# A change to a kernel

A Trainium2 kernel in Tile. Each change is traced through the code before it is run; then its result is given, and at the end why.

## The inputs

From the reference program:

~~~python
D_MODEL = 2048
BATCH = 1
SEQ = 256
DEPTH = 1
HEAD_DIM = 64
A_Q_HEADS = 12
A_KV_HEADS = 4
A_GROUP = A_Q_HEADS // A_KV_HEADS
WINDOW = 128
BLOCK = 128
B_HEADS = 12
C_HEADS = 4
C_HEAD_DIM = 128
MEM_TOKENS = 256
N_BRANCHES = 3
A_WIDTH = A_Q_HEADS * HEAD_DIM
A_KV_WIDTH = A_KV_HEADS * HEAD_DIM
B_WIDTH = B_HEADS * HEAD_DIM
C_WIDTH = C_HEADS * C_HEAD_DIM
EPS = 1e-6
NEG = -1e30
IN_SIZES = (A_WIDTH, A_KV_WIDTH, A_KV_WIDTH, A_WIDTH,
            B_WIDTH, B_WIDTH, B_WIDTH, B_WIDTH, B_HEADS,
            C_WIDTH, C_WIDTH,
            N_BRANCHES * D_MODEL)
IN_WIDTH = sum(IN_SIZES)
IN_OFFSETS = tuple(int(o) for o in np.cumsum(IN_SIZES)[:-1])
N_MEM = 256
CONV_WIDTH = D_MODEL // 2
CONV_K = 3
HG_HEADS = 8
HG_KEY_DIM = 128
HG_VAL_DIM = D_MODEL // 2 // HG_HEADS
HG_FWIDTH = HG_HEADS * HG_KEY_DIM
HG_VWIDTH = HG_HEADS * HG_VAL_DIM
HG_CHUNK = 64
LOG_TINY = 1e-30
MEM_HEADS = 4
MEM_HEAD_DIM = D_MODEL // 2 // MEM_HEADS
BRANCH_WIDTH = D_MODEL // 2
def setup_inputs(seed=0):
    out = dict(first_inputs(seed))
    for name, value in second_inputs(seed + 1).items():
        if name != "x":
            out[name + "_2"] = value
    return out
def setup_inputs(seed=0):
    import zlib
    import numpy as np
    out = dict(_drawn_inputs(seed))
    spreads = {}
    factors = {'norm_gain': 6.48,
     'mem_norm_gain': 8.0,
     'q_gain_a': 8.0,
     'k_gain_a': 8.0,
     'sinks_a': 54.904,
     'q_gain_b': 8.0,
     'k_gain_b': 8.0,
     'q_gain_c': 8.0,
     'k_gain_c': 8.0,
     'hg_norm_w_2': 200.0,
     'norm_mix_post_2': 104.276,
     'norm_mem_2': 200.0,
     'norm_ffn_pre_2': 77.742,
     'norm_ffn_post_2': 165.503,
     'conv_ffn_b_2': 200.0,
     'conv_mix_w_2': 4.508,
     'norm_mix_pre_2': 8.0,
     'mem_2': 2.878,
     'w_mem_kv_2': 2.872}
    for name, (base, spread) in spreads.items():
        noise = np.random.default_rng([zlib.crc32(name.encode()), seed]).standard_normal(out[name].shape)
        drawn = base * np.exp(spread * noise) if base else spread * noise
        out[name] = __import__('jax').numpy.asarray(drawn.astype(out[name].dtype))
    for name, factor in factors.items():
        out[name] = (out[name] * factor).astype(out[name].dtype)
    return out
~~~

## The kernel

This version passes the check below. Parts that the changes do not touch are left out, as marked.

~~~python
from contextlib import ExitStack
import concourse.bass as bass
import concourse.tile as tile
from concourse import mybir
from concourse._compat import with_exitstack
from concourse.masks import make_identity
F32 = mybir.dt.float32
F32R = mybir.dt.float32r
BF16 = mybir.dt.bfloat16
I8 = mybir.dt.int8
U8 = mybir.dt.uint8
AF = mybir.ActivationFunctionType
ALU = mybir.AluOpType
AX = mybir.AxisListType
P = 128
S = 256
D = 2048
NP = 8
KP = 4
UC = 256
EPS = 1e-6
NEG = -1e30
FFN = 5632
LN2_60 = 41.58883083359672
TWO_60 = float(2 ** 60)
class Kern:
    TAGS = {"h": 16, "m": 16, "ya": 8, "yb": 8, "ym": 8, "z": 8, "w": 5, "s": 3, "pt": 2, "e": 4}
    BANKS = {"u": 3, "m": 1, "a": 2, "b": 1, "o": 1}
    BOOST = 1500
    def __init__(self, ctx, tc):
        self.tc = tc
        self.nc = tc.nc
        pool = lambda name, **kw: ctx.enter_context(tc.tile_pool(name=name, bufs=1, **kw))
        self.cp = pool("const")
        self.wp = pool("weights")
        self.hp = pool("acts")
        self.pp = pool("psum", space=bass.MemoryType.PSUM)
        self.n = 0
        self.now = 0
        self.jobs = []
        self.exps = True
    def const(self, shape, dt=F32, name="c"):
        self.n += 1
        return self.cp.tile(shape, dt, name=f"{name}{self.n}", tag=f"{name}{self.n}")
    def t(self, tag, dt=F32, shape=None):
        self.n += 1
        return self.hp.tile(shape or [P, 2, S], dt, name=f"{tag}{self.n}", tag=tag,
                            bufs=self.TAGS[tag])
    def of(self, tag):
        return lambda dt=F32: self.t(tag, dt)
    def w(self):
        return self.t("w")
    def e(self, shape=None):
        return self.t("e", shape=shape or [P, S])
    def small(self, cols, name="sm", bufs=6, p=P):
        self.n += 1
        return self.hp.tile([p, cols], F32, name=f"{name}{self.n}", tag=name, bufs=bufs)
    def stat(self):
        return self.small(2, "st", 12)
    def ps(self, tag, shape=None):
        self.n += 1
        return self.pp.tile(shape or [P, 2, S], F32, name=f"{tag}{self.n}", tag=tag,
                            bufs=self.BANKS[tag])
    def first(self):
        return self.tc.high_priority(offset=self.BOOST)
    def exp_ln(self):
        self.tc.keep_in_program_order(
            self.nc.scalar.preload_act_table_set("natural_log_exp_and_others"))
    def sigmoid(self, out, x):
        with self.first():
            self.nc.scalar.activation(out, x, AF.Sigmoid)
            if self.jobs or self.exps:
                self.exp_ln()
    def start(self, gen, delay=0):
        job = [self.now + delay, gen]
        self.jobs.append(job)
        if delay == 0:
            self.step(job)
        return job
    def step(self, job):
        while True:
            try:
                wait = next(job[1])
            except StopIteration:
                self.jobs.remove(job)
                return
            if wait:
                job[0] = self.now + wait
                return
    def tick(self):
        self.now += 1
        for job in list(self.jobs):
            if job[0] <= self.now:
                self.step(job)
    def finish(self, jobs=None):
        while any(j in self.jobs for j in (list(self.jobs) if jobs is None else jobs)):
            self.tick()
    def piece(self, srcs, nk, cols):
        nc = self.nc
        self.n += 1
        raw = self.wp.tile([P, KP, UC], F32, name=f"raw{self.n}", tag="raw", bufs=4)[:, :nk, :cols]
        wh = self.wp.tile([P, KP, UC], F32R, name=f"wh{self.n}", tag="wh", bufs=4)[:, :nk, :cols]
        wl = self.wp.tile([P, KP, UC], F32R, name=f"wl{self.n}", tag="wl", bufs=4)[:, :nk, :cols]
        with self.first():
            for c0, src in srcs:
                n = src.shape[2]
                nc.sync.dma_start(out=raw[:, :, c0:c0 + n], in_=src)
            nc.scalar.copy(wh, raw)
            nc.vector.tensor_tensor(wl, raw, wh.bitcast(F32), op=ALU.subtract)
        return wh, wl
    def unit(self, W, kt, c0, acts, tok=False, perm=None, cols=UC, before=None):
        nc = self.nc
        ps = self.ps("u")
        first, made = True, 0
        for k0 in range(0, kt, KP):
            nk = min(KP, kt - k0)
            if perm is None:
                srcs = [(0, W[:, k0:k0 + nk, c0:c0 + cols])]
            else:
                srcs = [(d, W[:, k0:k0 + nk, s:s + n]) for d, s, n in perm]
            wh, wl = self.piece(srcs, nk, cols)
            order = [(m, j) for m in range(2 if cols > P else 1) for j in range(nk)]
            if before is not None:
                order.sort(key=lambda mj: mj[1] // 2)
            for m, j in order:
                kk = k0 + j
                if before is not None and m == 0 and j % 2 == 0:
                    while made < min(kk // 2 + 2, kt // 2):
                        before(made)
                        made += 1
                xh = acts[kk // 2][0][:, kk % 2, :]
                xl = acts[kk // 2][1][:, kk % 2, :]
                last = k0 + nk == kt and (m, j) == order[-1]
                if tok:
                    out = ps[:, m, :cols]
                    ts = slice(m * P, (m + 1) * P)
                    ops = ((xh[:, ts], wh[:, j, :]), (xh[:, ts], wl[:, j, :]),
                           (xl[:, ts], wh[:, j, :]))
                else:
                    n = min(P, cols)
                    out = ps[:n, m, :]
                    ms = slice(m * P, m * P + n)
                    ops = ((wh[:, j, ms], xh), (wh[:, j, ms], xl), (wl[:, j, ms], xh))
                for i, (a, b) in enumerate(ops):
                    nc.tensor.matmul(out, lhsT=a, rhs=b, start=first, stop=last and i == 2,
                                     skip_group_check=True)
                    first = False
            if k0 + nk < kt:
                self.tick()
        return ps
    def split(self, src, alloc):
        hi, lo = alloc(F32R), alloc(F32R)
        with self.first():
            self.nc.scalar.copy(hi, src)
            self.nc.vector.tensor_tensor(lo, src, hi.bitcast(F32), op=ALU.subtract)
        return hi, lo
    def rsqrt(self, out, ms):
        t = self.stat() if out.shape[-1] <= 4 else self.t("w", shape=list(out.shape))
        self.nc.scalar.activation(out, ms, AF.Ln, bias=self.eps[:out.shape[0]])
        self.nc.vector.tensor_scalar(t, ms, EPS, None, op0=ALU.add)
        self.rsqrt_end(out, t)
    def rsqrt_end(self, out, t):
        nc = self.nc
        nc.scalar.activation(out, out, AF.Exp, scale=-0.5)
        nc.vector.tensor_tensor(t, t, out, op=ALU.mult)
        nc.vector.scalar_tensor_tensor(t, t, -0.5, out, op0=ALU.mult, op1=ALU.mult)
        nc.vector.scalar_tensor_tensor(out, t, 1.5, out, op0=ALU.add, op1=ALU.mult)
    def rs_of(self, ss):
        nc = self.nc
        with self.first():
            ms, rs = self.stat(), self.small(2, "rs", 6)
            nc.vector.tensor_reduce(ms, ss.rearrange("p (t c) -> p t c", t=2), axis=AX.X,
                                    op=ALU.add)
            nc.scalar.activation(rs, ms, AF.Ln, bias=self.eps, scale=1.0 / D)
            nc.vector.tensor_scalar(ms, ms, 1.0 / D, EPS, op0=ALU.mult, op1=ALU.add)
            self.rsqrt_end(rs, ms)
        return rs
    def squares(self, ss, x, c):
        for t in range(2):
            self.n += 1
            junk = self.hp.tile([P, UC], BF16, name=f"junk{self.n}", tag="junk", bufs=1)
            self.nc.scalar.activation(junk, x[:, t, :], AF.Square,
                                      accum_out=ss[:, t * NP + c:t * NP + c + 1])
    def sums(self):
        return self.small(2 * NP, "ss", 3)
    def load_rows(self, src, alloc, eng):
        nat = []
        for c in range(NP):
            x = alloc()
            eng.dma_start(out=x, in_=src[:, :, c * UC:(c + 1) * UC])
            nat.append(x)
        return nat
    def turned(self, x, c, gain, alloc):
        nc = self.nc
        tp = self.ps("boaa"[c % 4])
        for f in range(2):
            for t in range(2):
                nc.tensor.transpose(tp[:, f, t * P:(t + 1) * P], x[:, t, f * P:(f + 1) * P],
                                    self.ident)
        hi, lo = alloc(F32R), alloc(F32R)
        with self.first():
            for f in range(2):
                gc = gain[:, 2 * c + f:2 * c + f + 1]
                nc.scalar.mul(hi[:, f, :], tp[:, f, :], gc)
                nc.vector.scalar_tensor_tensor(lo[:, f, :], tp[:, f, :], gc,
                                               hi[:, f, :].bitcast(F32), op0=ALU.mult,
                                               op1=ALU.subtract)
        return hi, lo
    def normed(self, nat, rs, gain, allocs, out):
        for c, x in enumerate(nat):
            for t in range(2):
                self.nc.vector.tensor_scalar(x[:, t, :], x[:, t, :], rs[:, t:t + 1], None,
                                             op0=ALU.mult)
            yield 1
            out.append(self.turned(x, c, gain, allocs[c % len(allocs)]))
    def spread(self, rs, RS):
        nc = self.nc
        ps = self.ps("m", [P, S])
        for t in range(2):
            dg = self.e([P, P])
            nc.vector.tensor_scalar(dg, self.ident, rs[:, t:t + 1], None, op0=ALU.mult)
            nc.tensor.matmul(ps[:, t * P:(t + 1) * P], lhsT=self.ones, rhs=dg, start=True,
                             stop=True)
        nc.vector.tensor_copy(RS, ps)
    def head_norm(self, ps, ones, gain, tag, scale=None):
        nc = self.nc
        out = self.t(tag)
        def job():
            src = ps
            if scale is not None:
                src = self.w()
                nc.vector.tensor_tensor(src, ps, scale, op=ALU.mult)
            with self.first():
                sq = self.w()
                nc.scalar.activation(sq, src, AF.Square)
            yield 2
            ms = self.ps("m")
            nc.tensor.matmul(ms.rearrange("p a b -> p (a b)"), lhsT=ones,
                             rhs=sq.rearrange("p a b -> p (a b)"), start=True, stop=True)
            with self.first():
                r = self.w()
                self.rsqrt(r, ms)
                nc.vector.scalar_tensor_tensor(out, src, gain, r, op0=ALU.mult, op1=ALU.mult)
        self.start(job())
        self.tick()
        return out
    def gated(self, out_ps, sz, hi, lo):
        nc = self.nc
        y = self.e(list(sz.shape))
        nc.vector.tensor_tensor(y, out_ps, sz, op=ALU.mult)
        nc.scalar.copy(hi, y)
        nc.vector.tensor_tensor(lo, y, hi.bitcast(F32), op=ALU.subtract)
    def silu(self, ps, tag):
        nc = self.nc
        out = self.t(tag)
        with self.first():
            sg = self.w()
            self.sigmoid(sg, ps)
            nc.vector.tensor_tensor(out, ps, sg, op=ALU.mult)
        self.tick()
        return out
    def copied(self, ps, tag, scale=None):
        out = self.t(tag)
        with self.first():
            if scale is None:
                self.nc.scalar.copy(out, ps)
            elif isinstance(scale, float):
                self.nc.scalar.mul(out, ps, scale)
            else:
                for t in range(2):
                    self.nc.scalar.mul(out[:, t, :], ps[:, t, :], scale[:, t:t + 1])
        self.tick()
        return out
    def windowed_pt(self, s):
        nc = self.nc
        tp = self.ps("b", [P, 3 * P])
        for i in range(3):
            nc.tensor.transpose(tp[:, i * P:(i + 1) * P], s[:, i * P:(i + 1) * P], self.ident)
        pt = self.t("pt", shape=[P, 3 * P])
        nc.vector.tensor_copy(pt, tp)
        return pt
    def softmax(self, sc):
# ... lines 283 to 295 left out
    def full_pt(self, p):
        nc = self.nc
        tp = self.ps("b")
        for k in range(2):
            for t in range(2):
                nc.tensor.transpose(tp[:, k, t * P:(t + 1) * P], p[:, t, k * P:(k + 1) * P],
                                    self.ident)
        pt = self.t("pt")
        nc.vector.tensor_copy(pt, tp)
        return pt
@with_exitstack
def body(ctx, tc, ins, out, dbg=None):
    nc = tc.nc
    K = Kern(ctx, tc)
    ctx.enter_context(tc.manual_schedule(engines={mybir.EngineType.PE}))
    a = ins
    col = lambda t, i: t[:, i:i + 1]
    kview = lambda w: w.rearrange("(k p) n -> p k n", p=P)
    tok = lambda v: v[0].rearrange("(t p) d -> p t d", p=P)
    rows = lambda v: v.rearrange("o (r c) -> (o r) c", c=P)
    rows3 = lambda v: v.rearrange("o j (r c) -> (o j r) c", c=P)
    nc.scalar.preload_act_table_set("natural_log_exp_and_others")
    K.eps = K.const([P, 1], name="eps")
    nc.vector.memset(K.eps, EPS)
    K.ident = K.const([P, P], name="ident")
    with tc.high_priority():
        make_identity(nc, K.ident)
    def columns(parts, name, eng, bank="b"):
        raw = K.e([P, P])
        n = 0
        for src in parts:
            nr, w = src.shape
            for i in range(P // w):
                eng.dma_start(out=raw[n:n + nr, i * w:(i + 1) * w], in_=src)
            n += nr
        tp = K.ps(bank, [P, P])
        nc.tensor.transpose(tp[:, :n], raw[:n, :], K.ident[:n, :n])
        res = K.const([P, n], name=name)
        nc.vector.tensor_copy(res, tp[:, :n])
        return res
    g_mem = columns([rows(a["mem_norm_gain"])], "v0", nc.sync)
    ones = K.ones = K.const([P, P], name="ones")
    nc.vector.memset(ones, 1.0)
    ones_h = K.const([P, P], name="onesh")
    nc.vector.memset(ones_h, 1.0 / P)
    ones_b = K.const([P, P], name="onesb")
    nc.vector.memset(ones_b, 0.0)
    for i in range(2):
        nc.vector.memset(ones_b[i * 64:(i + 1) * 64, i * 64:(i + 1) * 64], 1.0 / 64)
    w_in = kview(a["w_in"][0])
    wm = kview(a["w_mem_kv"][0])
    mem = K.load_rows(tok(a["mem"]), K.of("ya"), nc.scalar)
    memh = []
    ss = K.sums()
    def turn_mem(c):
        memh.append(K.turned(mem[c], c, g_mem, K.of("m")))
        K.squares(ss, mem[c], c)
    mk_ps = [K.unit(wm, 16, 0, memh, before=turn_mem)]
    rs_mem = K.rs_of(ss)
    RSm = K.small(S, "RS", 1)
    xn = K.load_rows(tok(a["x"]), K.of("ym"), nc.sync)
    v1 = columns([rows(a["norm_gain"]), rows(a["norm_mix_pre_2"]), rows(a["norm_mem_2"]),
                  rows(a["norm_ffn_pre_2"]), rows(a["hg_lower_bounds_2"]), rows(a["hg_norm_w_2"]),
                  a["q_gain_a"], a["k_gain_a"], a["q_gain_b"], a["k_gain_b"], a["q_gain_c"],
                  a["k_gain_c"], rows3(a["conv_mix_w_2"])], "v1", nc.gpsimd)
    g_x, g_mix, g_mem2, g_ffn = [v1[:, 16 * i:16 * i + 16] for i in range(4)]
    lbT, hgw, hgain, conv_mix = v1[:, 64:72], v1[:, 72:80], v1[:, 80:86], v1[:, 86:110]
    ssx = K.sums()
    for c in range(NP):
        K.squares(ssx, xn[c], c)
    rs_x = K.rs_of(ssx)
    K.spread(rs_mem, RSm)
    RSb = RSm.unsqueeze(1).broadcast_to([P, 2, S])
    hx = []
    x_job = K.start(K.normed(xn, rs_x, g_x, [K.of("h")], hx), 1)
    mk = [K.head_norm(mk_ps[0], ones_h, col(hgain, 5), "ym", RSb)]
    mk.append(K.head_norm(K.unit(wm, 16, UC, memh), ones_h, col(hgain, 5), "ym", RSb))
    mv = [K.copied(K.unit(wm, 16, 512 + c * UC, memh, tok=True), "ym", rs_mem) for c in range(2)]
    K.finish([x_job])
    hg_q = K.const([P, 3], name="hgq")
    for i, f in enumerate((0.125, 0.125, float(P ** -0.5))):
        nc.vector.tensor_scalar(col(hg_q, i), col(hgain, 2 * i), f, None, op0=ALU.mult)
    sinks = K.const([P, 12], name="sink")
    nc.gpsimd.dma_start(out=sinks, in_=a["sinks_a"][0].partition_broadcast(P))
    bfor = K.const([12, 1], name="bfor")
    nc.gpsimd.dma_start(out=bfor, in_=a["b_forget"].rearrange("o h -> h o"))
    cw = a["conv_ffn_w_2"]
    v2 = columns([rows(cw[:, 0, :]), rows(cw[:, 1, :])], "v2", nc.gpsimd)
    v3 = columns([rows(cw[:, 2, :]), rows(a["conv_ffn_b_2"])], "v3", nc.gpsimd)
    yh = {}
    def causal_probs(s, nm, dx):
        den = K.stat()
        for t, sl in ((0, slice(0, P)), (1, slice(P, 3 * P))):
            nc.scalar.activation(s[:, sl], s[:, sl], AF.Exp, bias=nm[:, t:t + 1],
                                 accum_out=den[:, t:t + 1])
        if dx is not None:
            e = K.stat()
            nc.scalar.activation(e, nm, AF.Exp, bias=dx)
            nc.vector.tensor_tensor(den, den, e, op=ALU.add)
        r = K.stat()
        nc.vector.reciprocal(r, den)
        for t, sl in ((0, slice(0, P)), (1, slice(P, 3 * P))):
            nc.vector.tensor_scalar(s[:, sl], s[:, sl], r[:, t:t + 1], None, op0=ALU.mult)
    def causal_pv(h, pt, pv, vpad):
        nc.tensor.matmul(pv, lhsT=vpad[:, 0, :], rhs=pt[:, :S], start=h % 2 == 0, stop=False,
                         skip_group_check=True)
        nc.tensor.matmul(pv[:, P:], lhsT=vpad[:, 1, :], rhs=pt[:, S:], start=False,
                         stop=h % 2 == 1, skip_group_check=True)
    def scores(sc, q, k):
        nc.tensor.matmul(sc[:, :P], lhsT=q[:, :P], rhs=k[:, :P], start=True, stop=True)
        nc.tensor.matmul(sc[:, P:], lhsT=q[:, P:], rhs=k, start=True, stop=True)
    def gate_y(pv, u, sz, name):
        if u % 2 == 0:
            yh.setdefault(name, []).append((K.t("y" + name, F32R), K.t("y" + name, F32R)))
        hi, lo = yh[name][-1]
        K.gated(pv, sz[u // 2][:, u % 2, :], hi[:, u % 2, :], lo[:, u % 2, :])
    vpads = []
    for i in range(2):
        t = K.t("yb", shape=[P, 2, 2, P])
        nc.gpsimd.memset(t, 0.0)
        vpads += [t[:, 0], t[:, 1]]
    def pad_v(h, src, c0):
        half = h % 2
        t = vpads[(h // 2 % 2) * 2 + half]
        nc.gpsimd.tensor_copy(t[:, :, half * 64:half * 64 + 64], src[:, :, c0:c0 + 64])
        return t
    OB = 2048
    ps = K.unit(w_in, 16, 5120, hx, cols=12)
    z = K.e([12, S])
    nc.scalar.activation(z, ps[:12, 0, :], AF.Identity, bias=bfor)
    def neg_log1p_exp(out, x):
        nc.scalar.activation(out, x, AF.Exp, scale=-1.0)
        nc.scalar.activation(out, out, AF.Ln, bias=1.0)
    az = K.e([12, S])
    nc.vector.scalar_tensor_tensor(az, z, -1.0, z, op0=ALU.mult, op1=ALU.max)
    neg_log1p_exp(az, az)
    lf = K.e([12, S])
    nc.vector.scalar_tensor_tensor(lf, z, 0.0, az, op0=ALU.min, op1=ALU.subtract)
    cum = K.e([12, S])
    one12 = K.e([12, S])
    nc.vector.memset(one12, 1.0)
    nc.vector.tensor_tensor_scan(cum, one12, lf, 0.0, op0=ALU.mult, op1=ALU.add)
    cT = K.const([P, 2, 12], name="cT")
    scratch = tc.dram_tile([12, S], F32, name="cum_scratch")
    nc.gpsimd.dma_start(out=scratch, in_=cum)
    def turn_cum():
        yield 4
        cT_ps = K.ps("b", [P, 2, 12])
        for t in range(2):
            nc.tensor.transpose(cT_ps[:, t, :], cum[:, t * P:(t + 1) * P], K.ident[:12, :12])
        nc.vector.tensor_copy(cT, cT_ps)
    K.start(turn_cum())
    qb, kb, vb, zb = [], [], [], []
    for c in range(3):
        qb.append(K.head_norm(K.unit(w_in, 16, OB + c * UC, hx), ones_b, col(hg_q, 1), "m"))
        kb.append(K.head_norm(K.unit(w_in, 16, OB + 768 + c * UC, hx), ones_b, col(hgain, 3), "m"))
        vb.append(K.copied(K.unit(w_in, 16, OB + 1536 + c * UC, hx, tok=True), "m"))
    pvs = {}
    def head_b(h):
        u = h // 2
        cb = K.e()
        nc.gpsimd.dma_start(out=cb, in_=scratch[h].partition_broadcast(P))
        vp = pad_v(h, vb[h // 4], (h % 4) * 64)
        yield 1
        sl = slice(h % 2 * 64, h % 2 * 64 + 64)
        sc = K.ps("a", [P, 3 * P])
        scores(sc, qb[u // 2][sl, u % 2, :], kb[u // 2][sl, u % 2, :])
        s = K.t("s", shape=[P, 3 * P])
        nc.vector.scalar_tensor_tensor(s[:, :P], sc[:, :P], cT[:, 0, h:h + 1], cb[:, :P],
                                       op0=ALU.add, op1=ALU.subtract)
        nc.vector.scalar_tensor_tensor(s[:, P:], sc[:, P:], cT[:, 1, h:h + 1], cb,
                                       op0=ALU.add, op1=ALU.subtract)
        for b in (0, 2):
            nc.gpsimd.affine_select(out=s[:, b * P:(b + 1) * P], in_=s[:, b * P:(b + 1) * P],
                                    pattern=[[-1, P]], compare_op=ALU.is_ge, fill=NEG, base=0,
                                    channel_multiplier=1)
# ... lines 472 to 474 left out
        causal_probs(s, nm, None)
        yield PROBS
        pt = K.windowed_pt(s)
        yield 2
        if h % 2 == 0:
            pvs["b"] = K.ps("o", [P, S])
# ... lines 481 to 483 left out
    PROBS = 4
    for c in range(3):
        zb.append(K.silu(K.unit(w_in, 16, OB + 2304 + c * UC, hx), "z"))
        if c == 0:
            jobs_b = [K.start(head_b(h), 1 + 2 * h) for h in range(12)]
    tiles = [(6 * (t // 3) + t % 3, 6 * (t // 3) + t % 3 + 3) for t in range(6)]
    where = {}
    qa = []
    for c in range(3):
        perm = []
        for m in range(2):
            for i in range(2):
                hd = tiles[2 * c + m][i]
                where[hd] = (c, m, i)
                perm.append((m * P + i * 64, hd * 64, 64))
        qa.append(K.head_norm(K.unit(w_in, 16, 0, hx, perm=perm), ones_b, col(hg_q, 0), "m"))
    ka = K.head_norm(K.unit(w_in, 16, 768, hx), ones_b, col(hgain, 1), "m")
    va = K.copied(K.unit(w_in, 16, 1024, hx, tok=True), "m")
    K.finish(jobs_b)
    rel = K.t("ya", shape=[P, 2, P])
    nc.gpsimd.iota(rel, pattern=[[-P, 2], [-1, P]], base=P, channel_multiplier=1,
                   allow_small_or_imprecise_dtypes=True)
    def head_a(h):
# ... lines 507 to 510 left out
        bias = K.e([P, 2, P])
        nc.gpsimd.tensor_scalar(bias, rel, -slope, None, op0=ALU.mult)
        nc.gpsimd.affine_select(out=bias[:, 0, :], in_=bias[:, 0, :], pattern=[[1, P]],
                                compare_op=ALU.is_gt, fill=NEG, base=0, channel_multiplier=-1)
        nc.gpsimd.affine_select(out=bias[:, 1, :], in_=bias[:, 1, :], pattern=[[-1, P]],
                                compare_op=ALU.is_ge, fill=NEG, base=0, channel_multiplier=1)
        vp = pad_v(h, va, kv * 64)
        yield 1
        sl = slice(half * 64, half * 64 + 64)
        sc = K.ps("a", [P, 3 * P])
        scores(sc, qa[c][sl, m, :], ka[sl, kv // 2, :])
        s = K.t("s", shape=[P, 3 * P])
        mx = K.stat()
        nc.vector.tensor_tensor(s[:, :P], sc[:, :P], bias[:, 1, :], op=ALU.add)
# ... lines 525 to 530 left out
        causal_probs(s, nm, sinks[:, h:h + 1])
        yield PROBS
        pt = K.windowed_pt(s)
        yield 2
        if h % 2 == 0:
            pvs["a"] = K.ps("o", [P, S])
# ... lines 537 to 539 left out
    def head_c(h):
        q, k = qc[h // 2][:, h % 2, :], mk[h // 2][:, h % 2, :]
        sc = K.ps("a")
        for t in range(2):
            nc.tensor.matmul(sc[:, t, :], lhsT=q[:, t * P:(t + 1) * P], rhs=k, start=True,
                             stop=True)
        p = K.softmax(sc)
        yield PROBS
        pt = K.full_pt(p)
        yield 2
        pv = K.ps("o", [P, S])
        for kt in range(2):
            nc.tensor.matmul(pv, lhsT=mv[h // 2][:, kt, (h % 2) * P:(h % 2 + 1) * P],
                             rhs=pt[:, kt, :], start=kt == 0, stop=kt == 1)
        gate_y(pv, h, zc, "m")
    za = []
    for c in range(3):
        za.append(K.silu(K.unit(w_in, 16, 1280 + c * UC, hx), "z"))
        if c == 0:
            jobs = [K.start(head_a(h), 1 + 2 * h) for h in range(12)]
    qc = [K.head_norm(K.unit(w_in, 16, 5132 + c * UC, hx), ones_h, col(hg_q, 2), "m")
          for c in range(2)]
    zc = [K.silu(K.unit(w_in, 16, 5644 + c * UC, hx), "z") for c in range(2)]
    left = max([j[0] for j in K.jobs] + [K.now]) - K.now
    jobs += [K.start(head_c(h), left + 1 + 2 * h) for h in range(4)]
    def merge(gates, branches, hx, jobs):
        merged = []
        def gate(i, c):
            W, c0 = gates[i]
            g = K.unit(W, 16, c0 + c * UC, hx)
            sg = K.w()
            K.sigmoid(sg, g)
            K.tick()
            return sg
        K.exps = False
        for c in range(NP):
            acc = None
            if c == 0:
                sgs = [gate(i, c) for i in range(3)]
                K.finish(jobs)
            for i, (Wb, kt, ys) in enumerate(branches):
                sg = sgs[i] if c == 0 else gate(i, c)
                u = K.unit(Wb, kt, c * UC, ys())
                with K.first():
                    if acc is None:
                        acc = K.w()
                        nc.vector.tensor_tensor(acc, u, sg, op=ALU.mult)
                    else:
                        nc.vector.tensor_tensor(sg, u, sg, op=ALU.mult)
                        nc.vector.tensor_tensor(acc, acc, sg, op=ALU.add)
                K.tick()
            merged.append(K.split(acc, K.of("m")))
        K.exps = True
        K.exp_ln()
        return merged
    merged = merge([(w_in, 6156 + D * i) for i in range(3)],
                   [(kview(a["w_branch_a"][0]), 6, lambda: yh["a"]),
                    (kview(a["w_branch_b"][0]), 6, lambda: yh["b"]),
                    (kview(a["w_branch_c"][0]), 4, lambda: yh["m"])], hx, jobs)
    taps = [v2[:, :44], v2[:, 44:], v3[:, :44]]
    conv_b = v3[:, 44:]
    nat = K.load_rows(tok(a["mem_2"]), K.of("h"), nc.scalar)
    ss = K.sums()
    for c in range(NP):
        K.squares(ss, nat[c], c)
    mem2h = []
    mem_job = K.start(K.normed(nat, K.rs_of(ss), g_mem2, [K.of("ya"), K.of("ym")], mem2h), 8)
    wo = kview(a["w_out"][0])
    x1 = tc.dram_tile([P, 2, D], F32, name="x1_scratch")
    ss = K.sums()
    nat = []
    for c in range(NP):
        cs = slice(c * UC, (c + 1) * UC)
        xr = K.w()
        nc.scalar.dma_start(out=xr, in_=tok(a["x"])[:, :, cs])
        ps = K.unit(wo, 16, c * UC, merged, tok=True)
        y = K.t("yb")
        with K.first():
            nc.vector.tensor_tensor(y, ps, xr, op=ALU.add)
        nc.gpsimd.dma_start(out=x1[:, :, cs], in_=y)
        K.squares(ss, y, c)
        nat.append(y)
        K.tick()
    K.finish([mem_job])
    w2 = kview(a["w_in_2"][0])
    wm2 = kview(a["w_mem_kv_2"][0])
    hx = []
    x_job = K.start(K.normed(nat, K.rs_of(ss), g_mix, [K.of("h")], hx), 6)
    mk2 = [K.copied(K.unit(wm2, 16, c * UC, mem2h), "m") for c in range(4)]
    mv2 = [K.copied(K.unit(wm2, 16, 1024 + c * UC, mem2h, tok=True), "m") for c in range(4)]
    K.finish([x_job])
    lb = K.const([P, 8], name="lb")
    t0 = K.const([P, 8], name="lbt")
    nc.vector.tensor_tensor(t0, lbT, lbT, op=ALU.subtract)
    nc.scalar.activation(t0, t0, AF.Exp)
    nc.vector.reciprocal(lb, t0)
    nc.vector.tensor_tensor(t0, t0, lb, op=ALU.mult)
    nc.vector.tensor_tensor(lb, t0, t0, op=ALU.subtract)
    nc.vector.tensor_scalar(lb, lb, 0.0, 1.0, op0=ALU.max, op1=ALU.min)
    oml = K.const([P, 8], name="oml")
    nc.vector.tensor_scalar(oml, lb, -1.0, 1.0, op0=ALU.mult, op1=ALU.add)
    llb = K.const([P, 8], name="llb")
    nc.vector.tensor_scalar(llb, lb, 1e-30, None, op0=ALU.add)
    nc.scalar.activation(llb, llb, AF.Ln, scale=TWO_60)
    nc.vector.tensor_scalar(llb, llb, LN2_60, None, op0=ALU.subtract)
    l1m = K.const([P, 8], name="l1m")
    nc.vector.tensor_scalar(l1m, oml, 2.0 ** -63, None, op0=ALU.max)
    nc.scalar.activation(l1m, l1m, AF.Ln)
# ... lines 648 to 650 left out
    for L in levels[1:] + (0,):
        m8 = K.const([P, P], I8, name="mask")
        nc.gpsimd.memset(mt, 1.0)
        if L == 0:
# ... lines 655 to 677 left out
    OF, OQ, OV, OG = 4096, 3072, 5120, 6144
    def forget(f_ps, c):
        az, ls, lf = K.w(), K.w(), K.w()
        kk, b = K.t("z"), K.t("z")
# ... lines 682 to 684 left out
        nc.vector.tensor_tensor(kk, ls, f_ps, op=ALU.subtract)
# ... lines 686 to 700 left out
    def hgrn(c, b, q, kk, v, sgate, hi, lo):
        for j in range(2):
# ... lines 703 to 711 left out
            def scaled(i):
                L = levels[i]
# ... lines 714 to 740 left out
            def level(i):
                L = levels[i]
# ... lines 743 to 795 left out
        hi, lo = K.t("yb", F32R), K.t("yb", F32R)
        yb2.append((hi, lo))
        last = max([j[0] for j in hg_jobs if j in K.jobs] + [K.now]) - K.now
# ... lines 799 to 801 left out
    def chain(gen):
        running.append(gen)
        while running[0] is not gen:
            yield 1
        yield from gen
        running.pop(0)
    def conv3(src, dst, taps, bias):
        if bias is None:
            nc.scalar.mul(dst, src, taps[2])
        else:
            nc.scalar.activation(dst, src, AF.Identity, scale=taps[2], bias=bias)
        for d, w in ((1, taps[1]), (2, taps[0])):
            nc.vector.scalar_tensor_tensor(dst[:, d:], src[:, :S - d], w, dst[:, d:],
                                           op0=ALU.mult, op1=ALU.add)
# ... lines 816 to 862 left out
    merged = merge([(w2, 8192 + D * i) for i in range(3)],
                   [(kview(wb2[0]), 8, lambda: ya2), (kview(wb2[1]), 8, lambda: yb2),
                    (kview(wb2[2]), 8, lambda: ym2)], hx, jobs)
    def post_gain(src, cs):
        t = K.e()
        nc.gpsimd.dma_start(out=t, in_=src[0, cs].partition_broadcast(P))
        return t.unsqueeze(1).broadcast_to([P, 2, UC])
    wo2 = kview(a["w_out_2"][0])
    K.exp_ln()
    ss = K.sums()
# ... lines 873 to 879 left out
        ps = K.unit(wo2, 16, c * UC, merged, tok=True)
# ... lines 881 to 887 left out
    ss = K.sums()
    hx = []
    def residual(c):
        y = mix[c]
        with K.first():
            for t in range(2):
                nc.vector.scalar_tensor_tensor(y[:, t, :], y[:, t, :], rs[:, t:t + 1],
                                               x1r[c][:, t, :], op0=ALU.mult, op1=ALU.add)
        hx.append(K.turned(y, c, g_ffn, K.of("h")))
        K.squares(ss, y, c)
        nc.gpsimd.dma_start(out=x2[:, :, c * UC:(c + 1) * UC], in_=y)
    wu = kview(a["w_ffn_up_2"][0])
    RS = K.small(S, "RS", 1)
    RSb = RS.unsqueeze(1).broadcast_to([P, 2, S])
# ... lines 902 to 926 left out
    ss = K.sums()
# ... lines 928 to 932 left out
        ps = K.unit(wd, FFN // P, c * UC, act, tok=True)
# ... lines 934 to 945 left out
_INS = ["x", "mem", "norm_gain", "mem_norm_gain", "w_in", "b_forget", "q_gain_a", "k_gain_a",
# ... lines 947 to 951 left out
def kernel(**inputs):
# ... lines 953 to 957 left out
    for name in _INS:
        arr = _np.ascontiguousarray(inputs[name])
        arrays[f"in_{name}"] = arr
        args[name] = nc.dram_tensor(f"in_{name}", arr.shape, F32, kind="ExternalInput").ap()
    out = nc.dram_tensor("out_0", (1, S, D), F32, kind="ExternalOutput").ap()
# ... lines 963 to 967 left out
~~~

## The check

Each version is built for the chip and then run in the instruction-level simulator with its race detector on. The run must end, and the outputs must be finite and agree with the reference within bounds. A version can fail by a data race, a semaphore race, a deadlock, NaN or inf, wrong values, a read of memory that it has not written, or a refusal by the build. The simulator fills memory that was never written with NaN and refuses most reads of bytes that still belong to an earlier tile. Tile gives a tile its slot at its first write; tiles of one tag take their slots in the order in which the code first writes them, while other ready work may be reordered; a deadlock over slots is found when the kernel is built. The race detector takes semaphore waits and drains, with what follows from them, as order. Queue order serves between TensorE's matmuls and transposes, except in the row-tile case below; on another engine it does not order a compute instruction's write after an earlier compute instruction's read, whatever the distance. It also counts as data races, when nothing orders them, two engines on one PSUM bank and 32-partition quadrant, reads included; two matmuls from different row tiles of one tiling mode into one bank and quadrant; and two Pool instructions in which different Q7 cores both read or both write the same 16 partitions, the cores being counted from each operand's start partition. A wait on an engine's compute instruction covers its earlier compute instructions. Most reads of SBUF or PSUM bytes last written under another tensor's name are refused, padding included.

## Change 1, to the kernel above

~~~diff
--- before.py
+++ after.py
@@ -1,4 +1,4 @@
-from contextlib import ExitStack
+from contextlib import ExitStack, contextmanager
 import concourse.bass as bass
 import concourse.tile as tile
 from concourse import mybir
@@ -61,11 +61,23 @@
         self.n += 1
         return self.pp.tile(shape or [P, 2, S], F32, name=f"{tag}{self.n}", tag=tag,
                             bufs=self.BANKS[tag])
-    def first(self):
-        return self.tc.high_priority(offset=self.BOOST)
+    def first(self, boost=1):
+        return self.tc.high_priority(offset=boost * self.BOOST)
     def exp_ln(self):
         self.tc.keep_in_program_order(
             self.nc.scalar.preload_act_table_set("natural_log_exp_and_others"))
+    @contextmanager
+    def in_order(self, engines):
+        traced = self.nc.cur_bb.bb.instructions
+        n = len(traced)
+        yield
+        for eng in engines:
+            mine = [i for i in traced[n:] if i.engine == eng]
+            for a, b in zip(mine, mine[1:]):
+                self.tc.add_manual_dep(
+                    b, a.name,
+                    mybir.DependencyInfo(mybir.DependencyClass.NoSync, mybir.DependencyReason.DATA),
+                    reason="in_order")
     def sigmoid(self, out, x):
         with self.first():
             self.nc.scalar.activation(out, x, AF.Sigmoid)
@@ -108,10 +120,11 @@
             nc.scalar.copy(wh, raw)
             nc.vector.tensor_tensor(wl, raw, wh.bitcast(F32), op=ALU.subtract)
         return wh, wl
-    def unit(self, W, kt, c0, acts, tok=False, perm=None, cols=UC, before=None):
+    def unit(self, W, kt, c0, acts, tok=False, perm=None, cols=UC, before=None,
+             ahead=2):
         nc = self.nc
         ps = self.ps("u")
-        first, made = True, 0
+        first, made = True, len(acts)
         for k0 in range(0, kt, KP):
             nk = min(KP, kt - k0)
             if perm is None:
@@ -119,30 +132,26 @@
             else:
                 srcs = [(d, W[:, k0:k0 + nk, s:s + n]) for d, s, n in perm]
             wh, wl = self.piece(srcs, nk, cols)
-            order = [(m, j) for m in range(2 if cols > P else 1) for j in range(nk)]
-            if before is not None:
-                order.sort(key=lambda mj: mj[1] // 2)
-            for m, j in order:
-                kk = k0 + j
-                if before is not None and m == 0 and j % 2 == 0:
-                    while made < min(kk // 2 + 2, kt // 2):
+            step = nk if before is None else 2
+            for j0 in range(0, nk, step):
+                js = range(j0, min(nk, j0 + step))
+                if before is not None:
+                    while made < min((k0 + j0) // 2 + ahead, kt // 2):
                         before(made)
                         made += 1
-                xh = acts[kk // 2][0][:, kk % 2, :]
-                xl = acts[kk // 2][1][:, kk % 2, :]
-                last = k0 + nk == kt and (m, j) == order[-1]
-                if tok:
-                    out = ps[:, m, :cols]
-                    ts = slice(m * P, (m + 1) * P)
-                    ops = ((xh[:, ts], wh[:, j, :]), (xh[:, ts], wl[:, j, :]),
-                           (xl[:, ts], wh[:, j, :]))
-                else:
-                    n = min(P, cols)
-                    out = ps[:n, m, :]
-                    ms = slice(m * P, m * P + n)
-                    ops = ((wh[:, j, ms], xh), (wh[:, j, ms], xl), (wl[:, j, ms], xh))
-                for i, (a, b) in enumerate(ops):
-                    nc.tensor.matmul(out, lhsT=a, rhs=b, start=first, stop=last and i == 2,
+                order = [(m, j, part) for low in range(2) for m in range(2 if cols > P else 1)
+                         for j in js for part in ((2,) if low else (0, 1))]
+                for m, j, part in order:
+                    kk = k0 + j
+                    x = acts[kk // 2][part == 1][:, kk % 2, :]
+                    w = wl if part == 2 else wh
+                    if tok:
+                        out, a, b = ps[:, m, :cols], x[:, m * P:(m + 1) * P], w[:, j, :]
+                    else:
+                        n = min(P, cols)
+                        out, a, b = ps[:n, m, :], w[:, j, m * P:m * P + n], x
+                    nc.tensor.matmul(out, lhsT=a, rhs=b, start=first,
+                                     stop=kk == kt - 1 and (m, j, part) == order[-1],
                                      skip_group_check=True)
                     first = False
             if k0 + nk < kt:
@@ -178,7 +187,7 @@
     def squares(self, ss, x, c):
         for t in range(2):
             self.n += 1
-            junk = self.hp.tile([P, UC], BF16, name=f"junk{self.n}", tag="junk", bufs=1)
+            junk = self.hp.tile([P, UC], BF16, name=f"junk{self.n}", tag="junk", bufs=2)
             self.nc.scalar.activation(junk, x[:, t, :], AF.Square,
                                       accum_out=ss[:, t * NP + c:t * NP + c + 1])
     def sums(self):
@@ -190,7 +199,7 @@
             eng.dma_start(out=x, in_=src[:, :, c * UC:(c + 1) * UC])
             nat.append(x)
         return nat
-    def turned(self, x, c, gain, alloc):
+    def turned(self, x, c, gain, alloc, boost=1):
         nc = self.nc
         tp = self.ps("boaa"[c % 4])
         for f in range(2):
@@ -198,11 +207,12 @@
                 nc.tensor.transpose(tp[:, f, t * P:(t + 1) * P], x[:, t, f * P:(f + 1) * P],
                                     self.ident)
         hi, lo = alloc(F32R), alloc(F32R)
-        with self.first():
+        with self.first(boost):
+            gcs = [gain[:, 2 * c + f:2 * c + f + 1] for f in range(2)]
             for f in range(2):
-                gc = gain[:, 2 * c + f:2 * c + f + 1]
-                nc.scalar.mul(hi[:, f, :], tp[:, f, :], gc)
-                nc.vector.scalar_tensor_tensor(lo[:, f, :], tp[:, f, :], gc,
+                nc.scalar.mul(hi[:, f, :], tp[:, f, :], gcs[f])
+            for f in range(2):
+                nc.vector.scalar_tensor_tensor(lo[:, f, :], tp[:, f, :], gcs[f],
                                                hi[:, f, :].bitcast(F32), op0=ALU.mult,
                                                op1=ALU.subtract)
         return hi, lo
@@ -322,18 +332,22 @@
         make_identity(nc, K.ident)
     def columns(parts, name, eng, bank="b"):
         raw = K.e([P, P])
+        n = sum(src.shape[0] for src in parts)
+        res = K.const([P, n], name=name)
         n = 0
         for src in parts:
             nr, w = src.shape
             for i in range(P // w):
                 eng.dma_start(out=raw[n:n + nr, i * w:(i + 1) * w], in_=src)
             n += nr
-        tp = K.ps(bank, [P, P])
-        nc.tensor.transpose(tp[:, :n], raw[:n, :], K.ident[:n, :n])
-        res = K.const([P, n], name=name)
-        nc.vector.tensor_copy(res, tp[:, :n])
-        return res
-    g_mem = columns([rows(a["mem_norm_gain"])], "v0", nc.sync)
+        def turn():
+            tp = K.ps(bank, [P, P])
+            nc.tensor.transpose(tp[:, :n], raw[:n, :], K.ident[:n, :n])
+            nc.vector.tensor_copy(res, tp[:, :n])
+        return res, turn
+    with tc.high_priority(offset=2 * K.BOOST):
+        g_mem, turn = columns([rows(a["mem_norm_gain"])], "v0", nc.scalar, "m")
+        turn()
     ones = K.ones = K.const([P, P], name="ones")
     nc.vector.memset(ones, 1.0)
     ones_h = K.const([P, P], name="onesh")
@@ -344,34 +358,61 @@
         nc.vector.memset(ones_b[i * 64:(i + 1) * 64, i * 64:(i + 1) * 64], 1.0 / 64)
     w_in = kview(a["w_in"][0])
     wm = kview(a["w_mem_kv"][0])
-    mem = K.load_rows(tok(a["mem"]), K.of("ya"), nc.scalar)
+    mem = []
+    def load_mem():
+        with K.first():
+            mem.append(K.t("ya"))
+            nc.sync.dma_start(out=mem[-1], in_=tok(a["mem"])[:, :, UC * len(mem) - UC:UC * len(mem)])
     memh = []
-    ss = K.sums()
     def turn_mem(c):
-        memh.append(K.turned(mem[c], c, g_mem, K.of("m")))
-        K.squares(ss, mem[c], c)
-    mk_ps = [K.unit(wm, 16, 0, memh, before=turn_mem)]
-    rs_mem = K.rs_of(ss)
-    RSm = K.small(S, "RS", 1)
+        while len(mem) < min(NP, c + 2):
+            load_mem()
+        memh.append(K.turned(mem[c], c, g_mem, K.of("m"), 2))
+    def raw_keys(ps):
+        t = K.w()
+        with K.first():
+            nc.scalar.copy(t, ps)
+        return t
+    ENG = mybir.EngineType
+    load_mem()
+    with K.in_order([ENG.Activation, ENG.DVE]):
+        turn_mem(0)
+        turn_mem(1)
+        mk_ps = K.unit(wm, 16, 0, memh, before=turn_mem, ahead=4)
+    mk = [raw_keys(mk_ps)]
+    last = [i for i in nc.cur_bb.bb.instructions if i.engine == ENG.Activation][-1]
     xn = K.load_rows(tok(a["x"]), K.of("ym"), nc.sync)
-    v1 = columns([rows(a["norm_gain"]), rows(a["norm_mix_pre_2"]), rows(a["norm_mem_2"]),
+    v1, turn_v1 = columns([rows(a["norm_gain"]), rows(a["norm_mix_pre_2"]), rows(a["norm_mem_2"]),
                   rows(a["norm_ffn_pre_2"]), rows(a["hg_lower_bounds_2"]), rows(a["hg_norm_w_2"]),
                   a["q_gain_a"], a["k_gain_a"], a["q_gain_b"], a["k_gain_b"], a["q_gain_c"],
                   a["k_gain_c"], rows3(a["conv_mix_w_2"])], "v1", nc.gpsimd)
     g_x, g_mix, g_mem2, g_ffn = [v1[:, 16 * i:16 * i + 16] for i in range(4)]
     lbT, hgw, hgain, conv_mix = v1[:, 64:72], v1[:, 72:80], v1[:, 80:86], v1[:, 86:110]
-    ssx = K.sums()
-    for c in range(NP):
-        K.squares(ssx, xn[c], c)
-    rs_x = K.rs_of(ssx)
-    K.spread(rs_mem, RSm)
-    RSb = RSm.unsqueeze(1).broadcast_to([P, 2, S])
     hx = []
-    x_job = K.start(K.normed(xn, rs_x, g_x, [K.of("h")], hx), 1)
-    mk = [K.head_norm(mk_ps[0], ones_h, col(hgain, 5), "ym", RSb)]
-    mk.append(K.head_norm(K.unit(wm, 16, UC, memh), ones_h, col(hgain, 5), "ym", RSb))
-    mv = [K.copied(K.unit(wm, 16, 512 + c * UC, memh, tok=True), "ym", rs_mem) for c in range(2)]
-    K.finish([x_job])
+    rs_of = {}
+    def first_norms():
+        ss = K.sums()
+        for c in range(NP):
+            with K.first(), tc.issue_after(last):
+                K.squares(ss, xn[c], c)
+            if c % 4 == 3:
+                yield 1
+        turn_v1()
+        K.start(K.normed(xn, K.rs_of(ss), g_x, [K.of("h")], hx), 1)
+        ss = K.sums()
+        for c in range(NP):
+            K.squares(ss, mem[c], c)
+            if c % 3 == 2:
+                yield 1
+        rs_of["mem"] = K.rs_of(ss)
+    K.start(first_norms())
+    mk.append(raw_keys(K.unit(wm, 16, UC, memh)))
+    mv_ps = []
+    for c in range(2):
+        mv_ps.append(K.unit(wm, 16, 512 + c * UC, memh, tok=True))
+        K.tick()
+    mv = [K.copied(ps, "ym", rs_of["mem"]) for ps in mv_ps]
+    K.finish()
     hg_q = K.const([P, 3], name="hgq")
     for i, f in enumerate((0.125, 0.125, float(P ** -0.5))):
         nc.vector.tensor_scalar(col(hg_q, i), col(hgain, 2 * i), f, None, op0=ALU.mult)
@@ -380,8 +421,8 @@
     bfor = K.const([12, 1], name="bfor")
     nc.gpsimd.dma_start(out=bfor, in_=a["b_forget"].rearrange("o h -> h o"))
     cw = a["conv_ffn_w_2"]
-    v2 = columns([rows(cw[:, 0, :]), rows(cw[:, 1, :])], "v2", nc.gpsimd)
-    v3 = columns([rows(cw[:, 2, :]), rows(a["conv_ffn_b_2"])], "v3", nc.gpsimd)
+    v2, turn_v2 = columns([rows(cw[:, 0, :]), rows(cw[:, 1, :])], "v2", nc.gpsimd)
+    v3, turn_v3 = columns([rows(cw[:, 2, :]), rows(a["conv_ffn_b_2"])], "v3", nc.gpsimd)
     yh = {}
     def causal_probs(s, nm, dx):
         den = K.stat()
@@ -420,7 +461,12 @@
         nc.gpsimd.tensor_copy(t[:, :, half * 64:half * 64 + 64], src[:, :, c0:c0 + 64])
         return t
     OB = 2048
+    RSm = K.small(S, "RS", 1)
+    K.spread(rs_of["mem"], RSm)
+    for t in mk:
+        nc.vector.tensor_tensor(t, t, RSm.unsqueeze(1).broadcast_to([P, 2, S]), op=ALU.mult)
     ps = K.unit(w_in, 16, 5120, hx, cols=12)
+    mk = [K.head_norm(t, ones_h, col(hgain, 5), "ym") for t in mk]
     z = K.e([12, S])
     nc.scalar.activation(z, ps[:12, 0, :], AF.Identity, bias=bfor)
     def neg_log1p_exp(out, x):
@@ -444,6 +490,8 @@
         for t in range(2):
             nc.tensor.transpose(cT_ps[:, t, :], cum[:, t * P:(t + 1) * P], K.ident[:12, :12])
         nc.vector.tensor_copy(cT, cT_ps)
+        turn_v2()
+        turn_v3()
     K.start(turn_cum())
     qb, kb, vb, zb = [], [], [], []
     for c in range(3):
~~~

### Trace

1. The diff, hunk by hunk.
 - Import: adds `contextmanager`.
 - `first(boost)` and `in_order`: priorities and NoSync edges, no buffers.
 - `unit`: takes `ahead`, sets `made = len(acts)`, and issues the `wl` matmuls after the `wh` ones; one "u" bank per unit.
 - `squares`: "junk" goes to two slots.
 - `turned`: both `hi` halves, then both `lo` halves.
 - `columns`: returns `res, turn`; the transpose of `raw` (tag "e") and the copy move into `turn()`; v0 uses bank "m".
 - Memory section: `load_mem` (tag "ya"), `raw_keys` (tag "w"), job `first_norms`, late `mv` copies (tag "ym").
 - v2/v3: `turn_v2`, `turn_v3` are kept for later.
 - `RSm`, `spread` and the mk scaling move after `OB`; `head_norm` for mk follows the 12-column unit.
 - `turn_cum`: calls `turn_v2()` and `turn_v3()` at its end. `TAGS` and `BANKS` are unchanged.

2. `unit`, first unit: kt=16, `ahead=4`, `made=2`. At k0=0, j0=0 the bound is min(0+4, 8)=4, so `before(2)` and `before(3)` run; at j0=2 it is 5, so `before(4)`. At k0=8, j0=0 the bound is min(8,8)=8. Each `acts[kk // 2]` exists when indexed. For k0=12 the last block has js=(2,3); its final order entry is (1, 3, 2), kk=15, so `stop` falls on the last matmul. With `before=None` and kt=6, the second piece has nk=2 and ends at kk=5. `x = acts[...][part == 1]` gives xh for parts 0 and 2, xl for part 1: the same three products as before. The one start lands on m=0, clearing the bank's bits as the Trainium skill's PSUM page describes; m=1 columns then find clear bits and overwrite. This is the earlier form in a new order.

3. Does `turn_mem` read unloaded rows? `while len(mem) < min(NP, c + 2): load_mem()` gives mem[0..1] at c=0 and mem[0..7] at c=6. The slice `UC * len(mem) - UC` follows the append, so mem[0] reads columns 0 to 256. Closed by the append standing first.

4. Can `in_order` form a cycle? Activation order is turn 0, turn 1, piece 0, turn 2, turn 3, and so on, matching trace order, which is also the PE order. Each transpose waits only on a mem tile and an earlier use of its bank. Every edge points from later to earlier traced work, and each tag in this block has a slot for every tile or reuses one whose last access is traced earlier, so no cycle comes from this block.

5. Is `rs_of["mem"]` set before `mv` reads it? `K.start(first_norms())` does xn 0..3 and yields. The mk unit ticks three times: tick 1 does xn 4..7; tick 2 runs `turn_v1()`, starts `normed`, and does mem 0..2; tick 3 does mem 3..5. Tick 4, in the first mv unit, does mem 6 and 7 and sets the entry. `mv` copies come at tick 11. `normed` begins at tick 3 and turns xn[7] at tick 11, so the "ym" slots have traced releases by then. `g_x` is written by `turn_v1()` at tick 2, before `normed` reads it.

6. Tag "w", five slots: mk0 and mk1 are held until their `head_norm`. First writes then run sq0, sq1, r0, t0. r0 is the fifth tile of the tag, and t0 needs a slot; sq0's last reader is the `ms` matmul, which precedes r0. So t0 takes sq0's slot, and r1, t1 take slots freed by job 0. Closes.

7. Tag "u", three banks: mk's bank is freed by `raw_keys`; two mv banks are held until tick 11, and nothing else opens a unit meanwhile. It fits.

8. Tag "e", four slots, `"e": 4`. Who holds slots after the v2/v3 hunk? `raw = K.e([P, P])` is written by the DMAs of `columns` for v2 and again for v3. The only reader is now `nc.tensor.transpose(tp[:, :n], raw[:n, :], ...)` inside `turn()`. Those two slots stay held until `turn_v2()` and `turn_v3()` execute.

 Following first writes of "e" in code order: v2 raw (slot A), v3 raw (B), dg for t=0 (C), dg for t=1 (D) in `spread`. Both dg tiles are freed by their matmuls. Then `z = K.e([12, S])` takes C and `az = K.e([12, S])` takes D. Next `lf = K.e([12, S])` is first written by `scalar_tensor_tensor(lf, z, 0.0, az, ...)`, needing a fifth slot while reading C and D.

9. Can any of the four be free before lf is written? z and az are inputs of the very instruction that first writes lf, so C and D cannot be. A and B need the v2 and v3 transposes. Those are traced in `turn_cum`, after `yield 4` and after `nc.tensor.transpose(cT_ps[:, t, :], cum[...], ...)`. PE is under `manual_schedule`, so they stand behind the cT transposes. These read `cum`, which `tensor_tensor_scan(cum, one12, lf, ...)` writes from lf.

 The loop is: lf waits for A or B; A waits for the v2 transpose; that waits for the cT transposes; those wait for cum; cum waits for lf.

10. Could the v2 transpose be moved ahead of the cT ones? Its `tp` is `K.ps("b", ...)`, a tag with one bank, and `cT_ps` of the same tag is first written before it. The first-write order of a tag is fixed, so even without the PE order `tp` must wait for `cT_ps`. Raising the priority of the raw DMAs changes nothing either, since A and B precede lf in the tag's order. In the earlier code `columns` transposed at once, leaving z, az, lf, cum to fill the four slots, and one12 to take a slot freed after lf.

11. Remaining hunks: `turned` writes disjoint halves f=0 and f=1, with `lo` after both `hi`. `squares` with two junk slots adds 512 bytes. mk scaling in place reads RSm after `spread` writes it. None of these is met before the slot cycle. `rs` and head code left out is not on this path.

12. Weighing: the cycle over tag "e" is fixed by the number of slots, the first-write order and data dependences, so it holds on every schedule. The slot wait is visible to the builder. No race or wrong value can be reached first. The forecast is a deadlock over slots found when the kernel is built, at the first write of `lf`.

Verdict before the run: it deadlocks (chance of passing: 3 in 100).

### Result

The version deadlocked.

~~~text
DeadlockException: Deadlock detected!
Tile h900_9336 (needed by I-9337, InstDMACopy from kernel.py::199) is waiting for a slot of tag 'h' of pool 'acts' (bufs=16); all of that tag's slots are held by h105_601, h106_602, h109_644, h110_645, h113_687, h114_688, h117_730, h118_731, h122_774, h123_775, h126_817, h127_818, h130_860, h131_861, h134_903, h135_904.
Tile e165_1042 (needed by I-1043, InstTensorScalarPtr from kernel.py::479) is waiting for a slot of tag 'e' of pool 'acts' (bufs=4); all of that tag's slots are held by e141_923, e143_927, e163_1036, e164_1038.
Tile wh193_1335 (needed by I-1338, InstTensorCopy from kernel.py::120) is waiting for a slot of tag 'wh' of pool 'weights' (bufs=4); all of that tag's slots are held by wh183_1200, wh187_1241, wh188_1271, wh189_1301.
Tile raw202_1468 (needed by I-1471, InstDMACopy from kernel.py::119) is waiting for a slot of tag 'raw' of pool 'weights' (bufs=4); all of that tag's slots are held by raw193_1334, raw197_1375, raw198_1405, raw199_1435.
If the tiles on a line above must be live at the same time, raise bufs= for their tag or give some of them another tag.
  line 1011, in kernel: with tile.TileContext(nc) as tc:
~~~

## Trying a fix

Steps 8 to 10 found this fault. The "e" line shows it: e165_1042 is lf, e163_1036 and e164_1038 are z and az, and e141_923 and e143_927 are the v2 and v3 raw tiles. The repair must trace both raw readers before z, without adding slots.

~~~diff
--- before.py
+++ after.py
@@ -468,4 +468,6 @@
     ps = K.unit(w_in, 16, 5120, hx, cols=12)
     mk = [K.head_norm(t, ones_h, col(hgain, 5), "ym") for t in mk]
+    turn_v2()
+    turn_v3()
     z = K.e([12, S])
     nc.scalar.activation(z, ps[:12, 0, :], AF.Identity, bias=bfor)
@@ -491,6 +493,4 @@
             nc.tensor.transpose(cT_ps[:, t, :], cum[:, t * P:(t + 1) * P], K.ident[:12, :12])
         nc.vector.tensor_copy(cT, cT_ps)
-        turn_v2()
-        turn_v3()
     K.start(turn_cum())
     qb, kb, vb, zb = [], [], [], []
~~~

Both transposes now precede the cT ones on PE and need only their DMAs, the identity and bank "b". They free two "e" slots, so z, az, lf and one12 fill four, and cum takes a slot that lf's instruction frees. No bytes are added and the turns stay deferred past the 12-column unit. The "h", "wh" and "raw" lines should be consequences. The remaining risk is a second fault in the reordered opening that the deadlock hid. Chance of passing: 87 in 100.

The patched version passed the check.

The run confirms that the build no longer stops and that no fault hidden behind it shows; the patched version was not run on a chip. The patch cures the fault. It gives up the turns' later place, after the cT transposes. In the first try's cause, "must trace both raw readers before z" is false: one of the two readers, traced as late as between `az` and `lf`, frees the slot that `lf` needs, and raws under another tag with free slots would not hold "e" at all.

## Why change 1 failed

A tile takes its slot at its first write, in code order within its tag, and holds it until its last access, here the read by the transpose. The first write and the code order come from the check's text, and the deadlock bears the rule out. The earlier kernel had the same tag and the same four slots; its `columns` transposed each raw at once, so v2 and v3 held no slot when `z` was first written.

On a chip. The build stops while the instructions are being ordered, so no program exists and nothing reaches a chip.

The trace in hindsight. The forecast was right. Step 9 decided it, with the slot count of step 8.

Three side statements are false.
- Step 10: "leaving z, az, lf, cum to fill the four slots, and one12 to take a slot freed after lf". `nc.vector.memset(one12, 1.0)` precedes the scan that first writes `cum`, so one12 takes the fourth slot and cum a freed one.
- Step 4: "Each transpose waits only on a mem tile and an earlier use of its bank". It also reads `self.ident`.
- Step 11: "None of these is met before the slot cycle". The calls of `turned` and `squares` in the memory section and in `first_norms`, and the scaling of mk, are all traced before `lf`. They were harmless there, not unreached.

The recounted ticks of step 5 and the `made` bounds of step 2 hold. The pass of the patched version, with the same `unit` and `in_order`, supports step 2 and the conclusion of step 4.

To carry over. When a change postpones the last reader of a tile with few slots, recount that tag's first writes in code order up to the moved reader, and check whether that reader, through its data, its engine's fixed order or the slot of its own output, depends on a tile still waiting for a slot of the tag.
